# A change to a kernel

A Trainium2 kernel in Tile. Each change is traced through the code before it is run; then its result is given, and at the end why.

## The inputs

From the reference program:

~~~python
D_MODEL = 1024
BATCH = 1
SEQ = 256
DEPTH = 1
CHUNK = 64
N_META = 16
ATT_HEADS = 8
HEAD_DIM = 64
ATT_WIDTH = ATT_HEADS * HEAD_DIM
Q_BLOCK = 128
SSM_WIDTH = D_MODEL // 2
SSM_GROUP = 16
SSM_GROUPS = SSM_WIDTH // SSM_GROUP
SSM_STATE = 64
N_EXPERTS = 32
TOP_K = 4
D_EXPERT = D_MODEL
SWIGLU_LIMIT = 7.0
SWIGLU_ALPHA = 1.702
LN_EPS = 1e-5
DEEPNORM_ALPHA = (2.0 * DEPTH) ** 0.25
DEEPNORM_BETA = (8.0 * DEPTH) ** -0.25
Q_OFF = 0
K_OFF = Q_OFF + ATT_WIDTH
V_OFF = K_OFF + ATT_WIDTH
F_OFF = V_OFF + ATT_WIDTH
U_OFF = F_OFF + ATT_HEADS
GA_OFF = U_OFF + SSM_WIDTH
GB_OFF = GA_OFF + D_MODEL
IN_COLS = GB_OFF + D_MODEL
kernel_name = "hybrid_fox_s5_moe_deepnorm"
~~~

## The kernel

This version passes the check below. Parts that the changes do not touch are left out, as marked.

~~~python
import math
from contextlib import ExitStack
import concourse.bass as bass
import concourse.tile as tile
from concourse import mybir
from concourse.masks import make_identity
from concourse._compat import with_exitstack
F32 = mybir.dt.float32
F32R = mybir.dt.float32r
BF16 = mybir.dt.bfloat16
I32 = mybir.dt.int32
U32 = mybir.dt.uint32
AF = mybir.ActivationFunctionType
ALU = mybir.AluOpType
AX = mybir.AxisListType
PSUM = bass.MemoryType.PSUM
ENG = mybir.EngineType
P = 128
D = 1024
KD = D // P
SEQ = 256
NMETA = 16
T = SEQ + NMETA
NH = 8
DH = 64
NG = 32
NC_ = 16
# ... lines 28 to 34 stand in the diff
M0 = NMETA // 2
TOPK = 4
CAP = 64
EPS = 1e-5
ALPHA = 2.0 ** 0.25
MAGIC = 12582912.0
NEG = -3.0e38
V_OFF, F_OFF, U_OFF, GA_OFF, GB_OFF, IN_COLS = 1024, 1536, 1544, 2056, 3080, 4104
@with_exitstack
def hybrid_trunk_kernel(ctx: ExitStack, tc: tile.TileContext, x, meta, ln_in_g, ln_in_b, w_in, b_f,
                        w_up_a, w_up_b, w_o, a_re, a_im, log_dt, b_re, b_im, c_re, c_im, ssm_d,
                        w_glu, b_glu, ln1_g, ln1_b, w_router, b_router, w_gate, b_gate, w_up, b_up,
                        w_down, b_down, ln2_g, ln2_b, out):
    nc = tc.nc
    V, S, G, TE = nc.vector, nc.scalar, nc.gpsimd, nc.tensor
    def bc(ap, axis, n):
        a = ap.unsqueeze(axis)
        shape = list(a.shape)
        shape[axis] = n
        return a.broadcast_to(shape)
    x2 = x.rearrange("b t d -> (b t) d")
    out2 = out.rearrange("b t d -> (b t) d")
    const = ctx.enter_context(tc.tile_pool(name="const", bufs=1))
    keep = ctx.enter_context(tc.tile_pool(name="keep", bufs=1))
    wA = ctx.enter_context(tc.tile_pool(name="wA", bufs=NWA))
    front, scan, att = ExitStack(), ExitStack(), ExitStack()
    ps = front.enter_context(tc.tile_pool(name="ps", bufs=6, space=PSUM))
    fk = ctx.enter_context(tc.tile_pool(name="fk", bufs=1, side="right"))
    sp = scan.enter_context(tc.tile_pool(name="sp", bufs=1, side="right"))
    psb = scan.enter_context(tc.tile_pool(name="psb", bufs=1, space=PSUM))
    ap_ = att.enter_context(tc.tile_pool(name="ap", bufs=1, side="right"))
    order = ExitStack()
    order.enter_context(tc.manual_schedule(engines={ENG.PE, ENG.SP}))
    def pst(cols, dt=F32, rows=P):
        t = ps.tile([P, 512], F32, name="ps", tag="ps")
        return t[:rows, :cols]
    xall = ap_.tile([P, 2, D], F32, name="xall", tag="pr1")
    xt = [xall[:, i] for i in range(2)]
    mt = ap_.tile([P, D], F32, name="mt", tag="pr0")
    ident = const.tile([P, P], F32, name="ident")
    make_identity(nc, ident)
    R_ARE, R_AIM, R_L1G, R_L1B, R_L2G, R_L2B, NROW = 16, 32, 48, 56, 64, 72, 80
    R_BGLU, R_D, R_BF, NROW2 = 0, 4, 8, 9
    prow0 = sp.tile([P, P], F32, name="prow0", tag="y", bufs=1)
# ... lines 79 to 93 stand in the diff
        nc.sync.dma_start(xt[0][:, n * 512:(n + 1) * 512], x2[0:P, n * 512:(n + 1) * 512])
    nc.sync.dma_start(mt[:NMETA], meta)
# ... lines 96 to 101 stand in the diff
    nc.sync.dma_start(prow[R_L1G:R_L1G + 8], ln1_g.rearrange("l (k p) -> (l k) p", p=P))
# ... lines 103 to 134 stand in the diff
    qA = keep.tile([P, NH, SEQ], F32, name="qA", tag="gate0")
    kA = keep.tile([P, NH, T], F32, name="kA", tag="gate1")
    wrg = keep.tile([P, KD, NE], F32, name="wrg")
    rsum = keep.tile([P, 2 * NE], F32, name="rsum")
    iot = const.tile([P, CAP], F32, name="iot")
    ioe = const.tile([P, NE], F32, name="ioe")
    tri = const.tile([P, P], BF16, name="tri")
    onesb = const.tile([P, P], BF16, name="onesb")
    def rsqrt_steps(y, hv):
        r = hv.shape[0]
        ti = const.tile([P, 1], I32, name="nti", tag="nti", bufs=3)[:r]
        t = const.tile([P, 1], F32, name="nt", tag="nt", bufs=3)[:r]
# ... lines 147 to 152 left out
    def norm_steps(halves_, res, eps=EPS):
        r = halves_[0].shape[0]
        rs, nm, mv = (t_[:r] for t_ in res)
        st = const.tile([P, 2, 6], F32, name="st", tag="st", bufs=3)[:r]
        va = const.tile([P, 1], F32, name="va", tag="va", bufs=3)[:r]
        for c, h_ in enumerate(halves_):
            yield V.bn_stats(st[:, c], h_)
# ... lines 160 to 163 left out
    def norm_tiles():
        return [const.tile([P, n], F32, name=t_, tag=t_, bufs=5) for t_, n in (("rs", 1), ("nm", 1), ("mv", 2))]
    def steps(n, *gens):
        gens = list(gens)
        while gens and n != 0:
            n -= 1
            gens = [g for g in gens if next(g, None) is not None]
# ... lines 171 to 213 stand in the diff
        return S.copy(uT[:, j], project(wu, j, 0, T))
    res = [norm_tiles() for _ in range(3)]
    gens = [norm_steps([t_[:, 0:512], t_[:, 512:]], r_) for t_, r_ in zip(xt, res)]
    sq = sp.tile([NMETA, D], F32, name="sq", tag="E", bufs=2)
    with tc.manual_schedule(engines={ENG.DVE, ENG.Activation, ENG.Pool}):
        for t_ in (wfp, bz, Mz, qA, kA):
            G.memset(t_, 0.0)
        G.tensor_scalar(prow[0:16].rearrange("j (g p) -> j g p", g=2), bc(ldt, 2, NS), 1.0, 1.0,
                        op0=ALU.mult, op1=ALU.mult)
        pp = pst(16)
        TE.transpose(pp, prow0[:16], ident[:16, :16])
        S.copy(pcol0, pp)
        rs_m, nm_m, sm = (t_[:NMETA] for t_ in res[2])
        va_m = const.tile([P, 1], F32, name="va", tag="va", bufs=3)[:NMETA]
        S.activation(sq, mt[:NMETA], AF.Identity, accum_out=sm[:, 0:1])
        steps(4, gens[0])
        V.tensor_scalar_mul(nm_m, sm[:, 0:1], -1.0 / D)
        S.activation(sq, mt[:NMETA], AF.Square, bias=nm_m, accum_out=sm[:, 1:2])
        steps(4, gens[1], gens[0])
        steps(4, gens[0], gens[1])
        V.tensor_scalar(va_m, sm[:, 1:2], 0.5 / D, 0.5 * EPS, op0=ALU.mult, op1=ALU.add)
        g = rsqrt_steps(rs_m, va_m)
# ... lines 236 to 269 stand in the diff
    S.copy(pcol2[:, :NROW2], pp)
    with tc.issue_after(xn.ins):
        mark = u_tile(1)
    with tc.issue_after(mark.ins):
        for i in range(4):
            G.tensor_scalar(wfp[:, :, 32 * i:32 * i + NH], wf, 1.0, 1.0, op0=ALU.mult, op1=ALU.mult)
        G.memset(ones, 1.0)
        G.tensor_scalar(identb, ident, 1.0, 1.0, op0=ALU.mult, op1=ALU.mult)
        G.memset(cmask, 0.0)
        G.affine_select(out=cmask, in_=cmask, compare_op=ALU.is_ge, fill=NEG, base=0,
                        pattern=[[-1, P]], channel_multiplier=1)
        G.iota(iot, pattern=[[1, CAP]], base=1, channel_multiplier=0, allow_small_or_imprecise_dtypes=True)
        G.iota(ioe, pattern=[[1, NE]], base=0, channel_multiplier=0, allow_small_or_imprecise_dtypes=True)
        G.memset(tri, 1.0)
        G.affine_select(out=tri, in_=tri, compare_op=ALU.is_gt, fill=0.0, base=0,
                        pattern=[[1, P]], channel_multiplier=-1)
        G.memset(onesb, 1.0)
    def pt16(name):
        return sp.tile([P, NPAIR], F32, name=name)
    def texp(dst, src, tag):
        a, n, b = (pt16(f"{tag}{i}") for i in range(3))
        ni = sp.tile([P, NPAIR], I32, name=f"{tag}i")
        V.tensor_scalar(a, src, 88.0, -88.0, op0=ALU.min, op1=ALU.max)
# ... lines 293 to 303 left out
        V.tensor_mul(dst, b, ni.bitcast(F32))
    dt_, mag, th = pt16("dt"), pt16("mag"), pt16("th")
    texp(dt_, col(0, 16), "xa")
    V.tensor_mul(mag, col(R_ARE, 16), dt_)
    texp(mag, mag, "xb")
    V.tensor_mul(th, col(R_AIM, 16), dt_)
# ... lines 310 to 312 left out
    pw2 = sp.tile([P, NLEV], F32, name="pw2")
    for i in range(NLEV):
        G.memset(pw2[:, i:i + 1], float(2 ** i))
    def reduce_2pi(dst, src, n):
        V.tensor_scalar(n, src, 1.0 / (2 * math.pi), MAGIC, op0=ALU.mult, op1=ALU.add)
        V.tensor_scalar_add(n, n, -MAGIC)
        V.scalar_tensor_tensor(dst, n, -C1, src, op0=ALU.mult, op1=ALU.add)
        V.scalar_tensor_tensor(dst, n, -C2, dst, op0=ALU.mult, op1=ALU.add)
        V.scalar_tensor_tensor(dst, n, -C3, dst, op0=ALU.mult, op1=ALU.add)
    reduce_2pi(hf, th, nn)
    NW = NLEV * NPAIR
    aw, nw, hw, h2, sn, cs = (sp.tile([P, NW], F32, name=n, tag=t_, bufs=b_) for n, t_, b_ in
# ... lines 325 to 333 left out
        V.scalar_tensor_tensor(sn, sn, c, h2, op0=ALU.add, op1=ALU.mult)
    V.scalar_tensor_tensor(sn, sn, 1.0, hw, op0=ALU.add, op1=ALU.mult)
    V.tensor_scalar_mul(cs, h2, -1.0 / f(14))
    for c in (1.0 / f(12), -1.0 / f(10), 1.0 / f(8), -1.0 / f(6), 1.0 / f(4), -1.0 / f(2)):
        V.scalar_tensor_tensor(cs, cs, c, h2, op0=ALU.add, op1=ALU.mult)
# ... lines 339 to 345 left out
    are, aim = col(R_ARE, 16), col(R_AIM, 16)
# ... lines 347 to 383 left out
        pt = pst(512)
# ... lines 385 to 419 left out
    def scan_b(u):
        q, j0, h = u // 2, 2 * u, u % 2
        for g2 in range(2):
            r = slice(g2 * NS, (g2 + 1) * NS)
            for o in range(2):
                c0 = 32 + 64 * o + 16 * g2
                G.tensor_scalar(bz[r, :, :, c0:c0 + 16], bb[r, 2 * o:2 * o + 2, j0:j0 + 2], 1.0, 1.0,
                                op0=ALU.mult, op1=ALU.mult)
        ux = sp.tile([P, CH], F32, name="ux", tag="ux", bufs=2)
        for o in range(2):
            S.copy(ux[64 * o:64 * o + 64], uT[64 * h:64 * h + 64, q, o::2])
        bT = sp.tile([P, 2, 2, P], F32, name="bT", tag="bT", bufs=2)
        if h == 0:
            Ms[q] = pst(P)
        pt = pst(512)
        for i in range(2):
            for jj in range(2):
                c, c0 = (2 * i + jj) * P, 32 - 32 * jj
                TE.transpose(pt[:, c:c + P], bz[:, i, jj, c0:c0 + P], ident)
        S.copy(bT.rearrange("p a b n -> p (a b n)"), pt)
        for i in range(2):
            for jj in range(2):
                r, j = slice(64 * h + 32 * jj, 64 * h + 32 * jj + 32), j0 + jj
                TE.matmul(Ms[q][r, r], bz[:, i, jj, 96:128], cT[i][:, 32 * j:32 * j + 32], start=i == 0, stop=i == 1,
                          skip_group_check=True)
        if h == 1:
            for r in (slice(32 * j, 32 * j + 32) for j in range(4)):
                S.copy(Mz[r, q % 2, r], Ms[q][r, r])
            Ms[q] = Mz[:, q % 2]
        W = sp.tile([P, 2, 2, CH], F32, name="W", tag="p1", bufs=3)
        Ws[u] = W, bT, ux
    def scan_u(u):
# ... lines 452 to 457 left out
        ec, es = (bc(E[:, i, 2 * h:2 * h + 2], 2, 2) for i in range(2))
        src = pb[:, :, :2 * CH].rearrange("p j (r n) -> p j r n", r=2)
        p2 = sp.tile([P, 2, 2, CH], F32, name="p2", tag="p2", bufs=3)
        V.tensor_mul(W, src, ec)
        V.tensor_mul(p2, src, es)
        G.tensor_add(W[:, :, 0], W[:, :, 0], p2[:, :, 1])
        G.tensor_sub(W[:, :, 1], W[:, :, 1], p2[:, :, 0])
# ... lines 465 to 467 left out
                V.tensor_tensor_scan(W[:, jj, i], mg, W[:, jj, i], 0.0, ALU.mult, ALU.add)
        p2 = sp.tile([P, 2, 2, CH], F32, name="p2", tag="p2", bufs=3)
        V.tensor_mul(p2, W, es)
        V.tensor_mul(W, W, ec)
# ... lines 472 to 479 stand in the diff
            pys[q] = pst(SEQ)
        py = pys[q]
        W = Ws[u][0]
        for o in range(2):
            for i in range(2):
                for jj in range(2):
                    j, r = 2 * u + jj, 64 * h + 32 * jj
                    c_ = cT[i][:, 32 * j:32 * j + 32] if o else cL[i][:, j]
                    TE.matmul(py[r:r + 32, o * P:(o + 1) * P], c_, W[:, jj, i, M0 - 1 + o:M0 - 1 + o + P],
                              start=o == 0 and i == 0, stop=o == 1 and i == 1, skip_group_check=True)
        if h == 1:
            TE.matmul(py[:, :P], Ms[q], uT[:, q, NMETA::2], start=False, stop=True, skip_group_check=True)
            y = sp.tile([P, T], F32, name="y", tag="y", bufs=1)[:, :SEQ]
            ya = sp.tile([P, T], F32, name="ya", tag="ya", bufs=1)[:, :SEQ]
            V.scalar_tensor_tensor(y.rearrange("p (m o) -> p o m", o=2),
                                   uT[:, q, NMETA:].rearrange("p (m o) -> p o m", o=2), col2(R_D + q),
                                   py.rearrange("p (o m) -> p o m", o=2), op0=ALU.mult, op1=ALU.add)
            S.activation(ya, y, AF.Square)
            V.tensor_scalar(ya, ya, 0.044715, 1.0, op0=ALU.mult, op1=ALU.add)
# ... lines 499 to 520 stand in the diff
    V.tensor_scalar_add(fx, pt, col2(R_BF))
    V.scalar_tensor_tensor(fa, fx, -1.0, fx, op0=ALU.mult, op1=ALU.min)
    S.activation(fa, fa, AF.Exp)
    S.activation(fa, fa, AF.Ln, bias=1.0)
    V.scalar_tensor_tensor(fx, fx, 0.0, fa, op0=ALU.min, op1=ALU.subtract)
    V.tensor_tensor_scan(Ft, ones, fx, 0.0, ALU.mult, ALU.add)
    for par, (ba, b2) in enumerate(((64, 96), (0, 32))):
        with tc.issue_after(amark.ins):
            S.copy(kA[b2:b2 + NH, par::2], bc(ident[b2:b2 + NH, b2 + par:b2 + NH:2], 2, T))
            S.copy(qA[ba:ba + NH, par::2], bc(ident[ba:ba + NH, ba + par:ba + NH:2], 2, SEQ))
        S.mul(kA[ba:ba + NH, par::2], bc(Ft[ba:ba + NH], 1, 4), -1.0)
        S.copy(qA[b2:b2 + NH, par::2], bc(Ft[b2:b2 + NH, NMETA:], 1, 4))
    def k_tile(j):
        pt = project(wk, j, 0, T)
        S.copy(kA[0:64, 2 * j], pt[0:64])
        S.copy(kA[64:128, 2 * j + 1], pt[64:128])
    def q_tile(j):
        pt = project(wq, j, NMETA, T)
        S.mul(qA[0:64, 2 * j], pt[0:64], 0.125)
        S.mul(qA[64:128, 2 * j + 1], pt[64:128], 0.125)
    vT = ap_.tile([P, 4, T], F32, name="vT")
    def v_tile(j):
        S.copy(vT[:, j], project(wv, j, 0, T))
    k_tile(0)
# ... lines 545 to 550 stand in the diff
    scan_b(0)
    scan_u(0)
    scan_b(1)
    tables(1)
# ... lines 555 to 560 left out
    wg = [wslice(GA_OFF)]
    pr = [ap_.tile([P, NH, NMETA + (i + 1) * P], F32, name=f"pr{i}", tag=f"pr{i}") for i in range(2)]
    def scores(h):
        for i in range(2):
            n = NMETA + (i + 1) * P
            sc = pst(n)
            TE.matmul(sc, qA[:, h, i * P:(i + 1) * P], kA[:, h, :n], start=True, stop=False)
            TE.matmul(sc[:, n - P:], identb, cmask, start=False, stop=True)
            sm = ap_.tile([P, 3], F32, name="sm", tag="sm", bufs=4)
            V.reduce_max(sm[:, 0:1], sc, AX.X, negate=True)
            S.activation(pr[i][:, h], sc, AF.Exp, bias=sm[:, 0:1], accum_out=sm[:, 1:2])
            V.reciprocal(sm[:, 2:3], sm[:, 1:2])
            S.mul(pr[i][:, h], pr[i][:, h], sm[:, 2:3])
# ... lines 574 to 595 left out
    wg.append(wslice(GA_OFF + 512))
    vmz = ap_.tile([P, 4, P], F32, name="vmz", tag="vmz")
    G.memset(vmz, 0.0)
    for j in range(4):
        for g in range(2):
            h = 2 * j + g
            S.copy(vmz[g * 64:g * 64 + 64, j, 16 * h:16 * h + 16], vT[g * 64:g * 64 + 64, j, 0:NMETA])
    vm = ap_.tile([P, 512], F32, name="vm")
    vn = ap_.tile([P, 2, 512], F32, name="vn", tag="vn")
    for dst, src in ((vm, lambda j: vmz[:, j]), (vn[:, 0], lambda j: vT[:, j, 16:144]),
                     (vn[:, 1], lambda j: vT[:, j, 144:272])):
        pt = pst(512)
        for j in range(4):
            TE.transpose(pt[:, j * P:(j + 1) * P], src(j), ident)
        S.copy(dst, pt)
    scan_u(5)
    scan_b(6)
    pm = ap_.tile([P, SEQ], F32, name="pm")
    pt = pst(SEQ)
    for i in range(2):
        pmc = ap_.tile([P, NH, NMETA], F32, name="pmc", tag="pmc", bufs=2)
# ... lines 617 to 624 stand in the diff
        for g in range(2):
            h = 2 * j + g
            pt = pst(384)
            TE.transpose(pt[:, 0:P], pr[0][:, h, 16:144], ident)
            TE.transpose(pt[:, P:2 * P], pr[1][:, h, 16:144], ident)
            TE.transpose(pt[:, 2 * P:3 * P], pr[1][:, h, 144:272], ident)
            pT = ap_.tile([P, 384], F32, name="pT", tag="pT", bufs=4)
            S.copy(pT, pt)
            pTs.append(pT)
        TE.matmul(pa, vm[:, j * P:(j + 1) * P], pm, start=True, stop=False, skip_group_check=True)
        for g in range(2):
            h = 2 * j + g
            TE.matmul(pa[g * 64:g * 64 + 64], vn[:, 0, h * 64:h * 64 + 64], pTs[g][:, 0:256],
                      start=False, stop=False, skip_group_check=True)
        for g in range(2):
# ... lines 640 to 649 stand in the diff
    scan_b(7)
    values(3)
    att.close()
    moe = ExitStack()
    wC = moe.enter_context(tc.tile_pool(name="wC", bufs=NWC, reuse_waits="tile"))
    pools = {"wA": wA, "wC": wC, "fk": fk, "keep": keep}
# ... lines 656 to 663 stand in the diff
    def expert_load(w, e, qtr, load=True):
# ... lines 665 to 672 stand in the diff
            nc.sync.dma_start(t_, w[0, e, qtr * 256:qtr * 256 + 256].rearrange("(k p) n -> p k n", p=P))
        return t_
    def prefetch(n):
        seq = [(w, e, qtr) for e in range(2) for w in (w_gate, w_up) for qtr in range(4)]
        seq += [(w_down, e, qtr) for qtr in range(4) for e in range(2)]
        for _ in range(n):
            w, e, qtr = seq[nload[0]]
            ready[(w.tensor.name, e, qtr)] = expert_load(w, e, qtr)
    prefetch(2)
    gate = [keep.tile([P, KD, SEQ], F32, name=f"gate{i}", tag=f"gate{i}") for i in range(2)]
    def gate_tile(i, hf_, j):
        S.activation(gate[i][:, 4 * hf_ + j], project(wg[2 * i + hf_], j, NMETA, T), AF.Tanh, scale=0.5)
# ... lines 685 to 690 left out
    wua = slab(w_up_a[0], 4)
    gate_tile(0, 1, 0)
    gate_tile(0, 1, 1)
    scan_out(6)
    gate_tile(0, 1, 2)
# ... lines 696 to 711 stand in the diff
    scan_out(7)
    up_a(2)
    up_a(3)
    wg.append(wslice(GB_OFF + 512))
# ... lines 716 to 719 left out
    wB = moe.enter_context(tc.tile_pool(name="wB", bufs=NWB, reuse_waits="tile"))
    pools["wB"] = wB
    wo = []
    for i in range(4):
        t_ = wB.tile([P, 2048], F32, name="w", tag="w").rearrange("p (k n) -> p k n", n=D)
        nc.sync.dma_start(t_, w_o[0, 256 * i:256 * i + 256].rearrange("(k p) n -> p k n", p=P))
        wo.append(t_)
# ... lines 727 to 734 left out
    wg_ = slab(w_glu[0], 4)
    for j in range(4):
        gate_tile(1, 1, j)
    prefetch(NWB - 4)
# ... lines 739 to 773 stand in the diff
    posm = keep.tile([P, 2, NE], F32, name="posm")
    over = keep.tile([P, 2, NE], F32, name="over")
    norms = [None, None]
    def raw(i):
        with tc.high_priority(offset=HP):
            rs, nm, mv = res_ = norm_tiles()
            g = norm_steps(po[i], res_, EPS / ALPHA ** 2)
            for n in range(2):
                steps(1, g)
                S.copy(z1[:, i, n * 512:n * 512 + 512], po[i][n])
            steps(-1, g)
            nb = mk.tile([P, NE], F32, name="nb", tag="nb")
            V.scalar_tensor_tensor(nb, rsum[:, :NE], nm, rsum[:, NE:], op0=ALU.mult, op1=ALU.add)
        norms[i] = rs, nm, nb
    def normed(i):
        rs, nm, _ = norms[i]
        S.activation(z1[:, i, :512], z1[:, i, :512], AF.Identity, scale=rs, bias=nm)
        V.tensor_scalar(z1[:, i, 512:], z1[:, i, 512:], rs, nm, op0=ALU.mult, op1=ALU.add)
    z1T = [None, None]
    xy = keep.tile([P, 2, KD, P], F32, name="xy", tag="gate0")
    XT = xy[:, 0]
    Ysb = xy[:, 1].rearrange("p k n -> p (k n)")
    def affine(k, out_, in_):
        if k % 2:
            V.tensor_scalar(out_, in_, col(R_L1G + k), col(R_L1B + k), op0=ALU.mult, op1=ALU.add)
        else:
            S.activation(out_, in_, AF.Identity, scale=col(R_L1G + k), bias=col(R_L1B + k))
    def transposed(i):
        z1T[i] = xy[:, 1] if i else fk.tile([P, KD, P], F32, name="z1T", tag="y2T")
        for k4 in range(2):
            pt = pst(512)
            for k in range(4):
                TE.transpose(pt[:, k * P:(k + 1) * P], z1[:, i, (4 * k4 + k) * P:(4 * k4 + k + 1) * P], ident)
            S.copy(z1T[i][:, 4 * k4:4 * k4 + 4].rearrange("p k n -> p (k n)"), pt)
    def route(i):
        pl = pst(NE)
        for k in range(KD):
            TE.matmul(pl, z1T[i][:, k], wrg[:, k], start=k == 0, stop=k == KD - 1)
# ... lines 812 to 817 left out
        with tc.high_priority(offset=HP):
# ... lines 819 to 822 left out
            V.tensor_tensor(oh, bc(ioe, 1, TOPK), bc(f8[:, :TOPK], 2, NE), ALU.is_equal)
            with nc.allow_low_precision(reason="sums of zeros and ones"):
                V.tensor_reduce(maskb[:, i], oh.rearrange("p j e -> p e j"), AX.X, ALU.add)
        return m8, oh
    def positions(i):
        pq = pst(NE)
# ... lines 829 to 832 left out
    def weigh(i, m8, oh):
        wt = mk.tile([P, 8], F32, name="wt", tag="wt")
        V.tensor_scalar_mul(wt[:, 4:5], m8[:, 0:1], -1.0)
        S.activation(wt[:, 0:4], m8[:, 0:4], AF.Exp, bias=wt[:, 4:5], accum_out=wt[:, 5:6])
        V.reciprocal(wt[:, 6:7], wt[:, 5:6])
        V.tensor_scalar_mul(wt[:, 0:4], wt[:, 0:4], wt[:, 6:7])
# ... lines 839 to 853 stand in the diff
            TE.matmul(pts[k // 4][:, (k % 4) * P:(k % 4 + 1) * P], z1[:, i, k * P:(k + 1) * P],
                      sel[:, i].rearrange("p e s -> p (e s)"), start=i == 0 and k % 4 == 0, stop=i == 1,
                      skip_group_check=True)
    def select(sel, p, i0, i1):
        V.tensor_tensor(sel[:, i0:i1], iot.unsqueeze(1).unsqueeze(1).broadcast_to([P, i1 - i0, 2, CAP]),
                        bc(posm[:, i0:i1, 2 * p:2 * p + 2], 3, CAP), ALU.is_equal)
    sel0 = mk.tile([P, 2, 2, CAP], F32, name="sel0", tag="sel0", bufs=1)
# ... lines 861 to 870 stand in the diff
        elif k == 3:
            r0 = route(0)
        elif k == 5:
            positions(0)
# ... lines 875 to 881 stand in the diff
    r1 = route(1)
    positions(1)
    select(sel0, 0, 1, 2)
    gather_mm(pts0, sel0, 1)
    for k in range(KD):
# ... lines 887 to 889 left out
    pq = pst(NE)
    for i in range(2):
        TE.matmul(pq, onesb, maskb[:, i], start=i == 0, stop=i == 1)
    cnt = keep.tile([P, NE + 1], F32, name="cnt")
    cnti = keep.tile([P, NE + 1], I32, name="cnti")
    V.tensor_copy(cnt[:, 0:NE], pq)
    V.reduce_max(cnt[:, NE:NE + 1], cnt[:, 0:NE], AX.X)
    V.tensor_copy(cnti, cnt)
    front.close()
    mp = moe.enter_context(tc.tile_pool(name="mp", bufs=1, side="right", reuse_waits="tile"))
    pg = moe.enter_context(tc.tile_pool(name="pg", bufs=2, space=PSUM, reuse_waits="tile"))
    py_ = moe.enter_context(tc.tile_pool(name="py", bufs=1, space=PSUM, reuse_waits="tile"))
    px = moe.enter_context(tc.tile_pool(name="px", bufs=2, space=PSUM, reuse_waits="tile"))
    ups = fk.tile([P, 2, 512], F32, name="ups", tag="y2T")
    acc = keep.tile([P, 2, D], F32, name="acc", tag="acc")
    def broadcast(r, n):
        pt = px.tile([P, 512], F32, name="px", tag="px")
        for k in range(4):
            TE.matmul(pt[:, k * P:(k + 1) * P], col(r + 4 * n + k).broadcast_to([P, P]), ident,
                      start=k == 0, stop=k == 3, skip_group_check=True)
        return pt
    def residual():
        for n in range(2):
            ns = slice(n * 512, n * 512 + 512)
            pg_, pb_ = broadcast(R_L1G, n), broadcast(R_L1B, n)
            for i in range(2):
                a = acc[:, i, ns]
                V.scalar_tensor_tensor(a, z1[:, i, ns], ALPHA, pg_, op0=ALU.mult, op1=ALU.mult)
                V.scalar_tensor_tensor(a, pb_, ALPHA, a, op0=ALU.mult, op1=ALU.add)
    def weights(p, sel):
        V.tensor_mul(sel, sel, bc(comb[:, :, 2 * p:2 * p + 2], 3, CAP))
        pt = px.tile([P, 512], F32, name="px", tag="px")
        for i in range(2):
            TE.transpose(pt[:, i * P:(i + 1) * P], sel[:, i].rearrange("p e s -> p (e s)"), ident)
        selT = mp.tile([P, SEQ], F32, name="selT", tag="selT", bufs=2)
        S.copy(selT, pt[:, :SEQ])
        return selT
    def gather(p):
        sel = mp.tile([P, 2, 2, CAP], F32, name="sel", tag="sel", bufs=1)
        select(sel, p, 0, 2)
        if p:
# ... lines 931 to 933 left out
            for k in range(KD):
# ... lines 935 to 957 left out
    def activate(e, pgt, put):
        up = ups[:, e % 2]
        V.tensor_scalar_min(pgt, pgt, 7.0)
        S.activation(up, pgt, AF.Sigmoid, scale=1.702)
        V.tensor_mul(up, up, pgt)
        V.tensor_scalar(put, put, 7.0, -7.0, op0=ALU.min, op1=ALU.max)
        V.scalar_tensor_tensor(up, put, 1.0, up, op0=ALU.add, op1=ALU.mult)
        return up
    def act_T(up):
        pt = px.tile([P, 512], F32, name="px", tag="px")
        for j in range(4):
            TE.transpose(pt[:, j * P:(j + 1) * P], up[:, j * P:(j + 1) * P], ident)
        aT = mp.tile([P, 4, 2, CAP], F32, name="aT", tag="aT", bufs=2)
        S.copy(aT.rearrange("p j h s -> p (j h s)"), pt)
        return aT
    def down(p, aTs, between=None):
        Yp = [py_.tile([P, 512], F32, name="Yp", tag=f"Yp{n}") for n in range(2)]
        for qtr in range(4):
# ... lines 976 to 978 left out
            for k, n in ((0, 0), (0, 1), (1, 0), (1, 1)):
                half, j = qtr // 2, 2 * (qtr % 2) + k
                for g in range(2):
                    TE.matmul(Yp[n][64 * g:64 * g + 64], aTs[g][:, j, half],
                              wd[g][:, k, n * 512:n * 512 + 512],
                              start=qtr == 0 and k == 0, stop=qtr == 3 and k == 1, skip_group_check=True)
        V.tensor_copy(Ysb[:, :512], Yp[0])
        S.copy(Ysb[:, 512:], Yp[1])
    def combine(p, selT):
        for i in range(2):
            for n in range(2):
# ... lines 990 to 992 left out
                V.tensor_add(acc[:, i, ns], acc[:, i, ns], pt)
    def down_bias(i):
        pt = px.tile([P, 512], F32, name="px", tag="px")
        bs = slice(2 * NE, 3 * NE)
        TE.matmul(pt[bs, 0:P], comb[:, i], ident, start=True, stop=True)
        cbT = mp.tile([P, SEQ], F32, name="cbT", tag="sel", bufs=1)[:, :P]
        V.tensor_copy(cbT[bs], pt[bs, 0:P])
        for n in range(2):
            pt = px.tile([P, 512], F32, name="px", tag="px")
            ns = slice(n * 512, n * 512 + 512)
            TE.matmul(pt, cbT[bs], bias[bs, ns], start=True, stop=True)
            V.tensor_add(acc[:, i, ns], acc[:, i, ns], pt)
    gb2 = []
    def norm_rows():
        gb2.append(keep.tile([P, 2, D], F32, name="gb2", tag="gate1"))
        for j, r in enumerate((R_L2G, R_L2B)):
            for n in range(2):
                S.copy(gb2[0][:, j, n * 512:n * 512 + 512], broadcast(r, n))
# ... lines 1011 to 1030 left out
    for qtr in range(3):
        for g in range(2):
            e = NE - 2 + g
            ready[w_down.tensor.name, e, qtr] = expert_load(w_down, e, qtr)
    lasts = [expert_load(w_down, NE - 2 + g, 3, load=False) for g in range(2)]
    for k in range(2):
        for g in range(2):
            part_load(lasts[g], w_down, NE - 2 + g, 3, k)
            ready[w_down.tensor.name, NE - 2 + g, 3] = lasts[g]
# ... lines 1040 to 1048 stand in the diff
                TE.transpose(pt[:, i * P:(i + 1) * P], z1[:, i, k * P:(k + 1) * P], ident)
            affine(k, h1Td[:, k], pt[:, :SEQ])
# ... lines 1051 to 1069 stand in the diff
                        pts = []
                        for ws, bb_, r, tag in ((wg_e, br, 0, "pg"), (wu_e, bu, 32, "pu")):
                            pt = pg.tile([P, 512], F32, name=tag, tag=tag)
                            TE.matmul(pt, ones[r:r + 1, 0:P], bb_[:, ns], start=True, stop=False)
                            for k in range(KD):
                                TE.matmul(pt, h1Td[:, k, i * P:(i + 1) * P], ws[k // 2][:, k % 2, ns],
                                          start=False, stop=k == KD - 1)
                            pts.append(pt)
                        V.tensor_scalar_min(a, pts[0], 7.0)
                        S.activation(sg, a, AF.Sigmoid, scale=1.702)
                        V.tensor_mul(sg, sg, a)
                        V.tensor_scalar(a, pts[1], 7.0, -7.0, op0=ALU.min, op1=ALU.max)
                        V.scalar_tensor_tensor(a, a, 1.0, sg, op0=ALU.add, op1=ALU.mult)
                        pt = px.tile([P, 512], F32, name="px", tag="px")
                        for j in range(4):
# ... lines 1085 to 1091 stand in the diff
                        pt = px.tile([P, 512], F32, name="px", tag="px")
                        for k in range(KD):
                            TE.matmul(pt, aT[:, k, i * P:(i + 1) * P], wd_e[k // 2][:, k % 2, ns],
                                      start=k == 0, stop=k == KD - 1)
                        V.scalar_tensor_tensor(acc[:, i, ns], pt, over[:, i, bass.ds(e, 1)], acc[:, i, ns],
                                               op0=ALU.mult, op1=ALU.add)
    with tc.manual_schedule(engines={ENG.PE, ENG.SP, ENG.DVE, ENG.Activation, ENG.Pool}):
        fin = [[pg.tile([P, 512], F32, name=t_, tag=t_) for t_ in ("pg", "pu")] for _ in range(2)]
        def sums(i):
            for n in range(2):
                TE.matmul(fin[i][n], ident, acc[:, i, n * 512:n * 512 + 512], start=True, stop=False)
# ... lines 1103 to 1106 left out
        def store(i, ns):
            (nc.scalar if i else nc.sync).dma_start(out2[i * P:(i + 1) * P, ns], acc[:, i, ns])
        def centred(i, c0, c1):
            ns = slice(c0, c1)
            V.scalar_tensor_tensor(acc[:, i, ns], fin[i][c0 // 512][:, c0 % 512:c0 % 512 + c1 - c0], res[i][2][:, 0:1],
                                   gm[:, ns], op0=ALU.subtract, op1=ALU.mult)
        def shifted(i, c0, c1):
            ns = slice(c0, c1)
            V.scalar_tensor_tensor(acc[:, i, ns], acc[:, i, ns], res[i][0], bt_[:, ns], op0=ALU.mult, op1=ALU.add)
            store(i, ns)
        def on_pool(i, c0, c1):
            ns = slice(c0, c1)
            S.activation(acc[:, i, ns], fin[i][c0 // 512][:, c0 % 512:c0 % 512 + c1 - c0], AF.Identity,
                         scale=res[i][0], bias=res[i][1])
            G.tensor_mul(acc[:, i, ns], acc[:, i, ns], gm[:, ns])
            G.tensor_add(acc[:, i, ns], acc[:, i, ns], bt_[:, ns])
# ... lines 1123 to 1141 left out
_INS = ["x", "meta", "ln_in_g", "ln_in_b", "w_in", "b_f", "w_up_a", "w_up_b", "w_o", "ssm_a_re", "ssm_a_im",
        "ssm_log_dt", "ssm_b_re", "ssm_b_im", "ssm_c_re", "ssm_c_im", "ssm_d", "w_glu", "b_glu", "ln1_g", "ln1_b",
        "w_router", "b_router", "w_gate", "b_gate", "w_up", "b_up", "w_down", "b_down", "ln2_g", "ln2_b"]
_OUTS = [((1, 256, 1024), "float32")]
def kernel(**inputs):
# ... lines 1147 to 1153 left out
    for name in _INS:
        a = _np.ascontiguousarray(inputs[name])
        arrays[f"in_{name}_dram"] = a
        args.append(nc.dram_tensor(f"in_{name}_dram", a.shape, _mybir.dt.from_np(a.dtype), kind="ExternalInput").ap())
    for i, (shape, dtype) in enumerate(_OUTS):
        dt = _mybir.dt.from_np(_np.dtype(dtype))
        args.append(nc.dram_tensor(f"out_{i}_dram", shape, dt, kind="ExternalOutput").ap())
# ... lines 1161 to 1164 left out
~~~

## The check

Each version is built for the chip and then run in the instruction-level simulator with its race detector on. The run must end, and the outputs must be finite and agree with the reference within bounds. A version can fail by a data race, a semaphore race, a deadlock, NaN or inf, wrong values, a read of memory that it has not written, or a refusal by the build. The simulator fills memory that was never written with NaN and refuses most reads of bytes that still belong to an earlier tile. Tile gives a tile its slot at its first write; tiles of one tag take their slots in the order in which the code first writes them, while other ready work may be reordered; a deadlock over slots is found when the kernel is built.

## Change 1, to the kernel above

~~~diff
--- before.py
+++ after.py
@@ -28,7 +28,7 @@
 NS = 64
 NPAIR = NG // 2
 NE = 32
-NWA, NWB, NWC = 4, 7, 4
+NWA, NWB, NWC = 6, 7, 5
 NLEV = 9
 HP = 120
 CH = T // 2
@@ -79,15 +79,15 @@
     prow = sp.tile([P, P], F32, name="prow")
     prow2 = sp.tile([P, P], F32, name="prow2", tag="ya", bufs=1)
     ldt = sp.tile([16, 2], F32, name="ldt")
-    def slab(src, kt, parts=2):
-        n = src.shape[1] // 2
+    def slab(src, kt):
+        n = src.shape[1]
         src = src.rearrange("(k p) n -> p k n", p=P)
-        vs = []
-        for i in range(2):
-            v_ = wA.tile([P, 2048], F32, name="w", tag="w")[:, :kt * n].rearrange("p (k n) -> p k n", n=n)
-            nc.sync.dma_start(v_, src[:, :, i * n:(i + 1) * n])
-            vs.append(v_)
-        return vs
+        nk, ks = 2048 // n, []
+        for k0 in range(0, kt, nk):
+            v_ = wA.tile([P, 2048], F32, name="w", tag="w").rearrange("p (k n) -> p k n", n=n)
+            nc.sync.dma_start(v_, src[:, k0:k0 + nk])
+            ks += [v_[:, k] for k in range(nk)]
+        return ks
     def wslice(c0):
         return slab(w_in[0, :, c0:c0 + 512], KD)
     for n in range(2):
@@ -96,6 +96,7 @@
     nc.sync.dma_start(xt[1], x2[P:2 * P, :])
     nc.sync.dma_start(prow0[0:8], ln_in_g.rearrange("(k p) -> k p", p=P))
     nc.sync.dma_start(prow0[8:16], ln_in_b.rearrange("(k p) -> k p", p=P))
+    wu = wslice(U_OFF)
     nc.sync.dma_start(ldt, log_dt.rearrange("l (j g) -> (l j) g", g=2))
     nc.sync.dma_start(prow[R_ARE:R_ARE + 16], a_re.rearrange("l (j g) p -> (l j) (g p)", g=2))
     nc.sync.dma_start(prow[R_AIM:R_AIM + 16], a_im.rearrange("l (j g) p -> (l j) (g p)", g=2))
@@ -103,32 +104,28 @@
     nc.sync.dma_start(prow[R_L1B:R_L1B + 8], ln1_b.rearrange("l (k p) -> (l k) p", p=P))
     nc.sync.dma_start(prow[R_L2G:R_L2G + 8], ln2_g.rearrange("l (k p) -> (l k) p", p=P))
     nc.sync.dma_start(prow[R_L2B:R_L2B + 8], ln2_b.rearrange("l (k p) -> (l k) p", p=P))
-    wu = wslice(U_OFF)
-    wf = sp.tile([P, KD, NH], F32, name="wf")
-    nc.sync.dma_start(wf, w_in[0, :, F_OFF:U_OFF].rearrange("(k p) n -> p k n", p=P))
     G.memset(prow2[:NROW2], 0.0)
     nc.sync.dma_start(prow2[R_BGLU:R_BGLU + 4], b_glu.rearrange("l (k p) -> (l k) p", p=P))
     nc.sync.dma_start(prow2[R_D:R_D + 4], ssm_d.rearrange("l (q g) c -> (l q) (g c)", g=8))
     nc.sync.dma_start(prow2[R_BF:R_BF + 1].rearrange("o (a b) -> o a b", b=32)[:, :, :NH], bc(b_f, 1, 4))
-    bt = [ap_.tile([P, NPAIR, NC_], F32, name=f"bt{i}", tag="pT", bufs=4) for i in range(2)]
-    for t_, a in zip(bt, (b_re, b_im)):
-        nc.sync.dma_start(t_, a.rearrange("l (j g) p c -> (l g p) j c", g=2))
     ctt = ap_.tile([P, 2, 4, NS], F32, name="ctt", tag="vmz")
     ct = [ctt[:, i] for i in range(2)]
     for t_, a in zip(ct, (c_re, c_im)):
         nc.sync.dma_start(t_, a.rearrange("l (q g) c p -> (l g c) q p", g=8))
+    bt = [ap_.tile([P, NPAIR, NC_], F32, name=f"bt{i}", tag="pT", bufs=4) for i in range(2)]
+    for t_, a in zip(bt, (b_re, b_im)):
+        nc.sync.dma_start(t_, a.rearrange("l (j g) p c -> (l g p) j c", g=2))
+    wf = sp.tile([P, KD, NH], F32, name="wf")
+    nc.sync.dma_start(wf, w_in[0, :, F_OFF:U_OFF].rearrange("(k p) n -> p k n", p=P))
     wk = wslice(512)
+    wq = wslice(0)
     wr = sp.tile([P, KD, NE], F32, name="wr")
     brow = sp.tile([1, NE], F32, name="brow")
-    nc.sync.dma_start(wr, w_router[0].rearrange("(k p) n -> p k n", p=P))
-    nc.sync.dma_start(brow, b_router)
     identb = ap_.tile([P, P], BF16, name="identb")
-    identr = const.tile([P, P], F32R, name="identr")
     cmask = ap_.tile([P, P], BF16, name="cmask")
     ones = const.tile([P, T], F32, name="ones")
     warm = const.tile([P, 1], F32, name="warm")
     S.activation(warm, ident[:, 0:1], AF.Identity)
-    S.copy(identr, ident)
     wfp = ap_.tile([P, KD, P], F32, name="wfp", tag="vn")
     bz = sp.tile([P, 2, 2, 160], F32, name="bz")
     Mz = sp.tile([P, 2, P], F32, name="Mz")
@@ -171,43 +168,15 @@
     pcol0 = sp.tile([P, 16], F32, name="pcol0")
     pcol = keep.tile([P, NROW], F32, name="pcol")
     pcol2 = keep.tile([P, 16], F32, name="pcol2")
-    hTh = fk.tile([P, KD, T], F32R, name="hTh", tag="hTh")
-    hTl = fk.tile([P, KD, T], F32R, name="hTl", tag="hTl")
+    hT = fk.tile([P, KD, T], F32, name="hT", tag="hT")
     def col(r, n=1):
         return pcol[:, r:r + n]
     def col2(r, n=1):
         return pcol2[:, r:r + n]
-    def lo(eng, dst, full, hi):
-        eng.tensor_sub(dst, full, hi.bitcast(F32))
-    whs = fk.tile([P, 4, 512], F32R, name="whs", tag="whs")
-    wls = fk.tile([P, 4, 512], F32R, name="wls", tag="wls")
-    piece = [0]
-    def halves(views, w=P, low=True, hi=()):
-        out = []
-        with tc.high_priority(offset=HP):
-            for v_, eng in views:
-                nk = v_.shape[1]
-                i = piece[0] % 4
-                piece[0] += 1
-                wh, wl = (t_[:, i, :nk * w].rearrange("p (k n) -> p k n", n=w) for t_ in (whs, wls))
-                if eng in hi:
-                    V.tensor_copy(wh, v_)
-                else:
-                    S.copy(wh, v_)
-                if low:
-                    lo(eng, wl, v_, wh)
-                out += [(wh[:, k], wl[:, k]) for k in range(nk)] if low else [(wh, wl)]
-        return out
-    def mm3(pt, lh, ll, rh, rl, first, last):
-        TE.matmul(pt, lh, rh, start=first, stop=False)
-        TE.matmul(pt, lh, rl, start=False, stop=False)
-        TE.matmul(pt, ll, rh, start=False, stop=last)
     def project(w, j, n0, n1):
-        v_ = w[j // 2][:, :, (j % 2) * P:(j % 2 + 1) * P]
-        hl = halves([(v_[:, 0:4], V), (v_[:, 4:8], G)])
         pt = pst(n1 - n0)
         for k in range(KD):
-            mm3(pt, *hl[k], hTh[:, k, n0:n1], hTl[:, k, n0:n1], k == 0, k == KD - 1)
+            TE.matmul(pt, w[k][:, j * P:(j + 1) * P], hT[:, k, n0:n1], start=k == 0, stop=k == KD - 1)
         return pt
     uT = sp.tile([P, 4, T], F32, name="uT")
     def u_tile(j):
@@ -236,34 +205,25 @@
         steps(-1, gens[0], gens[1], g)
         V.tensor_mul(nm_m, nm_m, rs_m)
         xn = S.activation(xt[0], xt[0], AF.Identity, scale=res[0][0], bias=res[0][1])
-        pp = pst(NROW)
-        TE.transpose(pp, prow[:NROW], ident[:NROW, :NROW])
-        V.tensor_copy(pcol, pp)
-        w0 = halves([(wu[0][:, 0:4, 0:P], V), (wu[0][:, 4:8, 0:P], G)], low=False)
         for n in range(2):
             ns = slice(n * 512, n * 512 + 512)
             V.tensor_scalar(xt[1][:, ns], xt[1][:, ns], res[1][0], res[1][1], op0=ALU.mult, op1=ALU.add)
             G.tensor_scalar(mt[:NMETA, ns], mt[:NMETA, ns], res[2][0][:NMETA], res[2][1][:NMETA],
                             op0=ALU.mult, op1=ALU.add)
-        lo(V, w0[0][1], wu[0][:, 0:4, 0:P], w0[0][0])
-        lo(G, w0[1][1], wu[0][:, 4:8, 0:P], w0[1][0])
         for k in range(KD):
             pt = pst(T)
             ks = slice(k * P, (k + 1) * P)
             for i in range(2):
                 TE.transpose(pt[:, NMETA + i * P:NMETA + (i + 1) * P], xt[i][:, ks], ident)
             TE.transpose(pt[:, 0:NMETA], mt[:NMETA, ks], ident[:NMETA, :NMETA])
-            hf_ = sp.tile([P, T], F32, name="hf_", tag="p2", bufs=3)
-            eng = G if k in (1, 3, 5) else V
-            S.activation(hf_, pt, AF.Identity, scale=pcol0[:, k:k + 1], bias=pcol0[:, 8 + k:9 + k])
-            if eng is G:
-                G.tensor_scalar(hTh[:, k], hf_, 1.0, 1.0, op0=ALU.mult, op1=ALU.mult)
+            if k % 2:
+                V.tensor_scalar(hT[:, k], pt, pcol0[:, k:k + 1], pcol0[:, 8 + k:9 + k], op0=ALU.mult, op1=ALU.add)
             else:
-                V.tensor_copy(hTh[:, k], hf_)
-            lo(eng, hTl[:, k], hf_, hTh[:, k])
-        pt = pst(T)
-        for k in range(KD):
-            mm3(pt, *(t_[:, k % 4] for t_ in w0[k // 4]), hTh[:, k], hTl[:, k], k == 0, k == KD - 1)
+                S.activation(hT[:, k], pt, AF.Identity, scale=pcol0[:, k:k + 1], bias=pcol0[:, 8 + k:9 + k])
+        pt = project(wu, 0, 0, T)
+        pp = pst(NROW)
+        TE.transpose(pp, prow[:NROW], ident[:NROW, :NROW])
+        V.tensor_copy(pcol, pp)
         amark = S.copy(uT[:, 0], pt)
     pp = pst(NROW2)
     TE.transpose(pp, prow2[:NROW2], ident[:NROW2, :NROW2])
@@ -472,8 +432,6 @@
         G.tensor_sub(W[:, :, 0, M0 - 1:], W[:, :, 0, M0 - 1:], p2[:, :, 1, M0 - 1:])
         G.tensor_add(W[:, :, 1, M0 - 1:], W[:, :, 1, M0 - 1:], p2[:, :, 0, M0 - 1:])
     y2T = fk.tile([P, 4, SEQ], F32, name="y2T", tag="y2T", bufs=1)
-    y2hl = keep.tile([P, 2, 4, SEQ], F32R, name="y2hl", tag="acc")
-    y2h, y2l = y2hl[:, 0], y2hl[:, 1]
     def scan_out(u):
         q, h = u // 2, u % 2
         if h == 0:
@@ -499,22 +457,10 @@
             V.tensor_mul(ya, ya, y)
             S.activation(ya, ya, AF.Tanh, scale=math.sqrt(2.0 / math.pi))
             V.scalar_tensor_tensor(y2T[:, q], ya, 1.0, y, op0=ALU.add, op1=ALU.mult)
-            S.copy(y2h[:, q], y2T[:, q])
-            lo(G, y2l[:, q], y2T[:, q], y2h[:, q])
     tables(0)
     u_tile(2)
     u_tile(3)
-    wsum = sp.tile([P, 2, NE], F32, name="wsum")
-    G.tensor_mul(wrg, wr, bc(col(R_L1B, KD), 2, NE))
-    V.tensor_reduce(wsum[:, 1], wrg.rearrange("p k n -> p n k"), AX.X, ALU.add)
-    G.tensor_mul(wrg, wr, bc(col(R_L1G, KD), 2, NE))
-    V.tensor_reduce(wsum[:, 0], wrg.rearrange("p k n -> p n k"), AX.X, ALU.add)
-    V.tensor_add(wsum[0:1, 1], wsum[0:1, 1], brow)
-    pt = pst(2 * NE)
-    TE.matmul(pt, ones[:, 0:P], wsum.rearrange("p a n -> p (a n)"), start=True, stop=True)
-    S.copy(rsum, pt)
-    wq = wslice(0)
-    pt = project([wfp], 0, 0, T)
+    pt = project([wfp[:, k] for k in range(KD)], 0, 0, T)
     fx = sp.tile([P, T], F32, name="fx", tag="y", bufs=1)
     fa = sp.tile([P, T], F32, name="fa", tag="ya", bufs=1)
     Ft = ap_.tile([P, T], F32, name="Ft")
@@ -545,6 +491,8 @@
     k_tile(1)
     k_tile(2)
     wv = wslice(V_OFF)
+    nc.sync.dma_start(wr, w_router[0].rearrange("(k p) n -> p k n", p=P))
+    nc.sync.dma_start(brow, b_router)
     k_tile(3)
     q_tile(0)
     q_tile(1)
@@ -617,8 +565,8 @@
         S.copy(pmc, pr[i][:, :, 0:NMETA])
         TE.transpose(pt[:, i * P:(i + 1) * P], pmc.rearrange("p h s -> p (h s)"), ident)
     S.copy(pm, pt)
-    yahl = keep.tile([P, 2, 4, SEQ], F32R, name="yahl", tag="z1")
-    yah, yal = yahl[:, 0], yahl[:, 1]
+    ya_ = keep.tile([P, 2, 4, SEQ], F32, name="ya_", tag="z1")
+    yaT, ybT = ya_[:, 0], ya_[:, 1]
     def values(j):
         pa = pst(SEQ)
         pTs = []
@@ -640,10 +588,18 @@
             h = 2 * j + g
             TE.matmul(pa[g * 64:g * 64 + 64, P:], vn[:, 1, h * 64:h * 64 + 64], pTs[g][:, 256:384],
                       start=False, stop=True, skip_group_check=True)
-        S.mul(yah[:, j], pa, 0.5 / ALPHA)
-        V.scalar_tensor_tensor(yal[:, j], pa, 0.5 / ALPHA, yah[:, j].bitcast(F32), op0=ALU.mult, op1=ALU.subtract)
+        S.mul(yaT[:, j], pa, 0.5 / ALPHA)
     values(0)
     scan_out(4)
+    wsum = sp.tile([P, 2, NE], F32, name="wsum")
+    G.tensor_mul(wrg, wr, bc(col(R_L1B, KD), 2, NE))
+    V.tensor_reduce(wsum[:, 1], wrg.rearrange("p k n -> p n k"), AX.X, ALU.add)
+    G.tensor_mul(wrg, wr, bc(col(R_L1G, KD), 2, NE))
+    V.tensor_reduce(wsum[:, 0], wrg.rearrange("p k n -> p n k"), AX.X, ALU.add)
+    V.tensor_add(wsum[0:1, 1], wsum[0:1, 1], brow)
+    pt = pst(2 * NE)
+    TE.matmul(pt, ones[:, 0:P], wsum.rearrange("p a n -> p (a n)"), start=True, stop=True)
+    S.copy(rsum, pt)
     values(1)
     values(2)
     scan_u(6)
@@ -656,8 +612,14 @@
     ready = {}
     nload = [0]
     slots = [("wC", "w")] * NWC + [("wB", "w")] * (NWB - 4) + [("wA", "w")] * NWA + [("keep", "gate1")]
-    slots += [("wB", "w")] * 4 + [("fk", t_) for t_ in ("whs", "wls", "hTh", "hTl")]
+    slots += [("wB", "w")] * 4 + [("fk", "hT")]
     first = slots[:NWC + NWB + NWA - 3] + [("keep", "acc")] + slots[NWC + NWB + NWA - 3:]
+    def homes():
+        out = list(first)
+        while len(out) < 12 * NE:
+            out += [s_ for s_ in slots if s_ != ("keep", "gate1") or len(out) < 12 * NE - 40]
+        return out[:12 * NE]
+    home = homes()
     def part_load(t_, w, e, qtr, k):
         r = 256 * qtr + 128 * k
         nc.sync.dma_start(t_[:, k], w[0, e, r:r + 128])
@@ -665,8 +627,7 @@
         key = (w.tensor.name, e, qtr)
         if key in ready:
             return ready.pop(key)
-        n = nload[0]
-        pool, tag = first[n] if n < len(first) else slots[(n - len(first)) % len(slots)]
+        pool, tag = home[nload[0]]
         nload[0] += 1
         t_ = pools[pool].tile([P, 2048], F32, name="w", tag=tag).rearrange("p (k n) -> p k n", n=D)
         if load:
@@ -696,16 +657,13 @@
     gate_tile(0, 1, 3)
     wg.append(wslice(GB_OFF))
     prefetch(2)
-    def up(w, yh, yl, d):
-        n = w[0].shape[2] // P
-        v_ = w[d // n][:, :, (d % n) * P:(d % n + 1) * P]
-        hl = halves([(v_, G if d % 2 else V)])
+    def up(w, y, d):
         pt = pst(SEQ)
         for k in range(4):
-            mm3(pt, *hl[k], yh[:, k], yl[:, k], k == 0, k == 3)
+            TE.matmul(pt, w[k][:, d * P:(d + 1) * P], y[:, k], start=k == 0, stop=k == 3)
         return pt
     def up_a(d):
-        pt = up(wua, yah, yal, d)
+        pt = up(wua, yaT, d)
         V.scalar_tensor_tensor(gate[0][:, d], gate[0][:, d], 1.0, pt, op0=ALU.add, op1=ALU.mult)
     up_a(0)
     up_a(1)
@@ -739,35 +697,28 @@
     wub = slab(w_up_b[0], 4)
     bh = mk.tile([P, 4], F32, name="bh")
     V.tensor_scalar_mul(bh, col2(R_BGLU, 4), 0.5)
-    ybh, ybl = yah, yal
     for j in range(4):
-        pt = up(wg_, y2h, y2l, j)
+        pt = up(wg_, y2T, j)
         tg = mk.tile([P, SEQ], F32, name="tg", tag="tg")
         S.activation(tg, pt, AF.Tanh, scale=0.25, bias=bh[:, j:j + 1])
-        V.scalar_tensor_tensor(tg, tg, 1.0, y2T[:, j], op0=ALU.add, op1=ALU.mult)
-        S.copy(ybh[:, j], tg)
-        lo(V, ybl[:, j], tg, ybh[:, j])
+        V.scalar_tensor_tensor(ybT[:, j], tg, 1.0, y2T[:, j], op0=ALU.add, op1=ALU.mult)
     po = [pw.tile([P, 2, 512], F32, name="po", tag="po"), [pst(512), pst(512)]]
     po[0] = [po[0][:, n] for n in range(2)]
     for i in range(2):
         for k in range(KD):
             ts = slice(NMETA + i * P, NMETA + (i + 1) * P)
             pt = po[i][k // 4][:, (k % 4) * P:(k % 4 + 1) * P]
-            for j, h_ in enumerate((hTh, hTl)):
-                TE.matmul(pt, h_[:, k, ts], identr, start=j == 0 and k % 4 == 0, stop=False, skip_group_check=True)
+            TE.matmul(pt, hT[:, k, ts], ident, start=k % 4 == 0, stop=False, skip_group_check=True)
     bias = bp.tile([3 * NE, D], F32, name="bias")
     for j, src in enumerate((b_gate, b_up, b_down)):
         nc.sync.dma_start(bias[NE * j:NE * j + NE], src[0])
-    mTh = fk.tile([P, KD, SEQ], F32R, name="mTh", tag="hTh")
-    mTl = fk.tile([P, KD, SEQ], F32R, name="mTl", tag="hTl")
+    mT = fk.tile([P, KD, SEQ], F32, name="mT", tag="hT")
     prefetch(NWA)
     for d in range(KD):
-        pt = up(wub, ybh, ybl, d)
+        pt = up(wub, ybT, d)
         m2 = mk.tile([P, SEQ], F32, name="m2", tag="m2")
         V.scalar_tensor_tensor(m2, gate[1][:, d], 1.0, pt, op0=ALU.add, op1=ALU.mult)
-        V.scalar_tensor_tensor(m2, m2, 0.125 / ALPHA, gate[0][:, d], op0=ALU.mult, op1=ALU.add)
-        S.copy(mTh[:, d], m2)
-        lo(V, mTl[:, d], m2, mTh[:, d])
+        V.scalar_tensor_tensor(mT[:, d], m2, 0.125 / ALPHA, gate[0][:, d], op0=ALU.mult, op1=ALU.add)
     z1 = keep.tile([P, 2, D], F32, name="z1", tag="z1")
     comb = keep.tile([P, 2, NE], F32, name="comb")
     maskb = keep.tile([P, 2, NE], BF16, name="maskb")
@@ -839,15 +790,12 @@
         V.tensor_mul(oh, oh, bc(wt[:, 0:4], 2, NE))
         V.tensor_reduce(comb[:, i], oh.rearrange("p j e -> p e j"), AX.X, ALU.add)
         V.scalar_tensor_tensor(over[:, i], posm[:, i], float(CAP), comb[:, i], op0=ALU.is_gt, op1=ALU.mult)
-    def mm3_acc(pt, lh, ll, rh, rl, last):
-        TE.matmul(pt, lh, rh, start=False, stop=False, skip_group_check=True)
-        TE.matmul(pt, lh, rl, start=False, stop=False, skip_group_check=True)
-        TE.matmul(pt, ll, rh, start=False, stop=last, skip_group_check=True)
+    def output(i, k):
+        for n in range(2):
+            TE.matmul(po[i][n], mT[:, k, i * P:(i + 1) * P], wo[k // 2][:, k % 2, n * 512:n * 512 + 512],
+                      start=False, stop=k == KD - 1, skip_group_check=True)
     for k in range(KD):
-        v_ = wo[k // 2][:, k % 2].rearrange("p (a n) -> p a n", a=2)
-        hl = halves([(v_[:, 0:1], V), (v_[:, 1:2], G)], w=512)
-        for n in range(2):
-            mm3_acc(po[0][n], mTh[:, k, 0:P], mTl[:, k, 0:P], *hl[n], k == KD - 1)
+        output(0, k)
     raw(0)
     def gather_mm(pts, sel, i):
         for k in range(KD):
@@ -861,10 +809,7 @@
     pts0 = pw.tile([P, 2, 512], F32, name="po", tag="po")
     pts0 = [pts0[:, n] for n in range(2)]
     for k in range(KD):
-        v_ = wo[k // 2][:, k % 2].rearrange("p (a n) -> p a n", a=2)
-        hl = halves([(v_[:, 0:1], V), (v_[:, 1:2], G)], w=512)
-        for n in range(2):
-            mm3_acc(po[1][n], mTh[:, k, P:], mTl[:, k, P:], *hl[n], k == KD - 1)
+        output(1, k)
         if k == 1:
             transposed(0)
             normed(0)
@@ -875,7 +820,7 @@
             select(sel0, 0, 0, 1)
         elif k == 6:
             gather_mm(pts0, sel0, 0)
-    prefetch(2 + 4 + 4)
+    prefetch(len(first) - nload[0])
     raw(1)
     transposed(1)
     normed(1)
@@ -1040,9 +985,14 @@
     order.close()
     anyc = nc.values_load(cnti[0:1, NE:NE + 1], min_val=0, max_val=SEQ)
     with tc.If(anyc > CAP):
-        def slot(pool):
-            return pool.tile([P, 2048], F32, name="w", tag="w")
-        h1Td = slot(wB).rearrange("p (k t) -> p k t", k=KD)
+        free = [s_ for s_ in slots if s_ != ("keep", "gate1")]
+        for s_ in home[-8:]:
+            free.remove(s_)
+        free.sort(key=lambda s_: ("wC", "fk", "wB", "wA").index(s_[0]))
+        def slot(n):
+            pool, tag = free[n]
+            return pools[pool].tile([P, 2048], F32, name="w", tag=tag)
+        h1Td = slot(0).rearrange("p (k t) -> p k t", k=KD)
         for k in range(KD):
             pt = px.tile([P, 512], F32, name="px", tag="px")
             for i in range(2):
@@ -1051,19 +1001,19 @@
         with tc.For_i(0, NE, 1) as e:
             ce = nc.values_load(cnti[0:1, bass.ds(e, 1)], min_val=0, max_val=SEQ)
             with tc.If(ce > CAP):
-                def weights_of(w, pool):
+                def weights_of(w, n):
                     ts = []
                     for qtr in range(4):
-                        ts.append(slot(pool).rearrange("p (k n) -> p k n", n=D))
+                        ts.append(slot(n + qtr).rearrange("p (k n) -> p k n", n=D))
                         nc.sync.dma_start(ts[-1], w[0, bass.ds(e, 1), qtr * 256:qtr * 256 + 256]
                                           .rearrange("o (k p) n -> p (o k) n", p=P))
                     return ts
-                scr = slot(wC)
+                scr = slot(1)
                 a, sg, br, bu = scr[:, 0:512], scr[:, 512:1024], scr[0:1, 1024:], scr[32:33, 1024:]
                 nc.sync.dma_start(br, b_gate[0, bass.ds(e, 1), :])
                 nc.sync.dma_start(bu, b_up[0, bass.ds(e, 1), :])
-                aT = slot(wB).rearrange("p (k t) -> p k t", k=KD)
-                wg_e, wu_e = weights_of(w_gate, wB), weights_of(w_up, wA)
+                aT = slot(2).rearrange("p (k t) -> p k t", k=KD)
+                wg_e, wu_e = weights_of(w_gate, 3), weights_of(w_up, 7)
                 for i in range(2):
                     for n in range(2):
                         ns = slice(n * 512, n * 512 + 512)
@@ -1085,7 +1035,7 @@
                             TE.transpose(pt[:, j * P:(j + 1) * P], a[:, j * P:(j + 1) * P], ident)
                         V.tensor_copy(aT[:, 4 * n:4 * n + 4, i * P:(i + 1) * P],
                                       pt.rearrange("p (k t) -> p k t", k=4))
-                wd_e = weights_of(w_down, wA)
+                wd_e = weights_of(w_down, 7)
                 for i in range(2):
                     for n in range(2):
                         ns = slice(n * 512, n * 512 + 512)
~~~

### Trace

1. The diff in order.
- Constants: `NWA` 4→6, `NWC` 4→5.
- `slab`: K-major tiles instead of two column halves, returning a per-k list.
- Loads on SP: `wu` earlier, `wf` and `bt` later, `wq` earlier, `wr`/`brow` after `wv`.
- `identr`, `hTh/hTl`, `whs/wls`, `halves`, `mm3`, `lo` removed; `hT` (fk, tag `hT`) added; `project` uses one fp32 matmul per k.
- Front block: hT written by S or V straight from PSUM; `pcol` transpose after the projection.
- `y2hl` removed; wsum block moved after `scan_out(4)`.
- `yahl` becomes `ya_`, holding `yaT` and `ybT` (tag `z1`).
- `slots`, `first`, new `home`; `up`, `po`, `mT`, `output`; the last prefetch count.
- Overflow branch: `free` list and `slot(n)`.

2. Shapes of `slab`. For `wslice`, n=512, nk=4, k0=0,4: two tiles, eight views [P,512]. `project` takes `w[k][:, j*P:(j+1)*P]`, j up to 3, inside 512. For `w_up_a`/`w_up_b`, n=1024, nk=2, kt=4: two tiles, four views; `up` reaches d=7, column 1024. For `w_glu`, the four `b_glu` columns imply n=512: one tile, four views. `[wfp[:, k] for k in range(KD)]` with j=0 gives [P,128]. Every operand of these matmuls is F32 on both sides in SBUF, output in PSUM. Closed.

3. Can SP block on a wA slot whose reader on PE needs a later load? With six slots: wu 0,1; wk 2,3; wq 4,5; wv 0,1; wg[0] 2,3; wg[1] 4,5; wua 0,1; wg[2] 2,3; wg[3] 4,5; wg_ 2; wub 3,0.
- wv needs `u_tile(2)` and `u_tile(3)`, both earlier on PE.
- wg[0] needs `k_tile(3)`, earlier; wg[1] needs the q tiles, some in lines left out.
- wg[3] needs `gate_tile(0, 1, 0..3)`, printed earlier.
- wg_ needs the `gate_tile(1, 0, j)` calls, wg[2]'s readers, and wub then needs all `up_a`, since each d now reads every k. The calls for d=4..7 are left out. From `wg_ = slab(w_glu[0], 4)` to the `mT` loop all lines are printed and none of these calls is among them, so those calls had to precede `gate_tile(1, 1, j)` on PE. wg_ is issued on SP just before those gate tiles, and nothing in `up_a` waits for a later load. No cycle.
- wub needs wua and wg[2]; the old wg_ already waited for wg[2]'s readers.

4. Prefetch counts. `slots` is wC×5, wB×3, wA×6, gate1, wB×4, hT = 20. `first` cuts at 5+7+6-3=15, so wC 0–4, wB 5–7, wA 8–13, gate1 14, acc 15, wB 16–19, hT 20: 21 entries. The old numbers were 2+2+3+4+10=21, so no prefetch is hidden. Now 2+2+3+6=13, and the last call loads 8.
- First four: wC. The three at `prefetch(NWB - 4)`: wC, wB, wB; wB is registered by then.
- The six at `prefetch(NWA)`: the third spare wB (wo holds four of seven), then wA slots 1,4,5,2,3. Slot 3 holds wub's first half, so SP waits until `up(wub, ybT, 7)`; PE needs nothing SP would issue later, and the bias DMA stands before. Fine.
- The last eight: wA slot 0, gate1 after the mT loop, acc, wo's four, and hT after `output(1, 7)`. All these readers precede in the code. `seq` has 24 entries, so index 20 is legal.

5. Does acc as index 15 hang? Index 15 is up of expert 1, quarter 3; formerly index 12, quarter 0 of the same matrix. `acc` is first written in `residual`, whose call is left out. It had to follow at least the reader of index 12 on PE, because `residual` broadcasts four px tiles through two buffers. Nothing printed puts it between quarters of one expert, but that call is unseen.

6. `home` to its end. The comprehension sees the length at the start of a pass: 21, 41, ..., 341 are below 344 and add 20, giving 361. From 361 the pass omits gate1: 380, then 399, cut to 384. Last gate1 load: 341+14=355, against 372 before ((372-21)%20=11). `gb2` takes gate1 in `norm_rows`; a place safe after 372 is also after 355. Total loads 12·32=384 match `home`.

7. Which slots hold live weights across the If? The last 8 loads come just before `order.close()`, and no printed line consumes them before the If. In the last passes, 361–379 is wC×5, wB×3, wA×6, wB×4, hT and 380–383 is wC×4. So 376–378 are wB, 379 is hT, 380–383 are wC. Removing these leaves wC×1, wB×4, wA×6 = 11, so n runs 0..10.
- h1Td: wC. With 380–383 live, the fifth buffer, that of 365, is the free one.
- scr, aT, wg_e[0..1]: wB×4. wg_e[2..3], wu_e[0..3]: wA×6.
- wd_e uses entries 7–10, wA again: four of six buffers, freed by the gate and up matmuls before it in the body.
The question whether h1Td can be overwritten in the loop closes: the body allocates nothing in wC. The live wB three plus four make seven. No slot deadlock.

8. Space. Front phase: wA +16 KiB; fk loses 17 KiB (hTh, hTl) and 16 KiB (whs, wls) and gains 8.5 KiB; identr -0.5. Net -9 KiB. Later: wC +8 KiB, net -1 KiB. Tag `acc` stays, sized by the weight and `acc`. Tag `hT` is 8·272·4=8704 bytes, covering the 8192-byte weights. No growth at either peak.

9. Front block. Every column of hT[:, k] is written from pt: 0:16 from mt, 16:272 from xt. k even on S, odd on V; pt rotates through 6 banks, each released by one reader. `project(wu, 0, 0, T)` follows k=7. `pcol` is copied by V before `amark`; its first printed readers, `texp` and after, come later in the code. prow rows 0:16 are written by Pool from ldt, 16:80 by DMAs, all issued before. V and S may read PSUM; no Pool instruction does. Closed.

10. wsum. `wr` and `brow` are now filled after wv, and the only printed readers moved past `scan_out(4)`. The sp pool still lives, since `scan_out(7)` comes later. PSUM at that point: Ms[3] from `scan_b(6)`, pys[2], and one tile for wsum, within six. The V and Pool work before this matmul needs no later PE result. rsum is read in `raw`, far later.

11. Accumulation and reuse. po: `start=k % 4 == 0` clears the written bits of its bank once; k=1..3 overwrite clear columns, then `output` adds with start=False to k=7. The Trainium skill's PSUM page allows exactly this, first_mm only on the first matmul there. mT shares hT's slot; its first write waits for the po matmuls, earlier on PE. yaT and ybT are disjoint halves of `ya_`; z1 reuses them in `raw(0)`, after `up(wub, ybT, ...)`. y2T keeps its factor 2, and `scale=0.25` and `0.125 / ALPHA` are unchanged.

12. Values. The split products become plain fp32 ones, and hi+lo of hT becomes hT itself, so precision does not drop. Hidden uses of `halves`, `lo` or `identr` cannot be seen; every printed one is replaced.

13. Weighing. No certain fault was found. The riskiest new access is h1Td and the overflow tiles beside the pending last eight weights; `for s_ in home[-8:]: free.remove(s_)` closes it with counts 1, 4 and 6. The remaining doubt is a slot deadlock through the left-out call places, first of all that of `residual`. The forecast is a pass.

Verdict before the run: it passes the check (chance of passing: 84 in 100).

### Result

The version passed the check. It also gave the right result on a Trainium2 chip.

## Why change 1 passed

A near version deadlocked:

~~~text
DeadlockException: Deadlock detected!
Tile w_5839 (needed by I-5766, BassTileConditionalBlock from kernel.py::987) is waiting for a slot of tag 'w' (without tag= or offset=, a tile's tag is its name) of pool 'wB' (bufs=7); only 1 of that tag's slots is held (by w_5737), but this control-flow block can't start until as many are free as its body uses.
If the tiles on a line above must be live at the same time, raise bufs= for their tag or give some of them another tag.
  line 1110, in kernel: with _tile.TileContext(nc, schedule_with_timeline_sim=True) as tc:
~~~

From that version to this one:

~~~diff
--- before.py
+++ after.py
@@ -821,5 +821,5 @@
         elif k == 6:
             gather_mm(pts0, sel0, 0)
-    prefetch(NWC + 4)
+    prefetch(len(first) - nload[0])
     raw(1)
     transposed(1)
@@ -989,4 +989,5 @@
         for s_ in home[-8:]:
             free.remove(s_)
+        free.sort(key=lambda s_: ("wC", "fk", "wB", "wA").index(s_[0]))
         def slot(n):
             pool, tag = free[n]
~~~

The weakest place is slot supply for the overflow branch. `home[-8:]` is wB×3, hT, wC×4, so `free` keeps wC×1, wB×4, wA×6.

`free.sort(...)` puts wB before wA. `slot(0)` is wC, `scr`, `aT` and two gate quarters are the four wB tiles, and entries 5 to 10 are wA. Entries 7 to 10 serve `w_up` and then `w_down`, so the body makes 4 wB tiles and 10 wA tiles. The pending eight hold at most 3 of 7 wB slots and no wA slot.

Without the sort, `free` runs wC, wA×6, wB×4. `weights_of(w_up, 7)` and `weights_of(w_down, 7)` then make 8 wB tiles for 7 slots. The message says pool 'wB' (bufs=7) has 1 slot held, by w_5737, and that the block cannot start until as many are free as its body uses. Six were free. That entry rule comes from the message. How it counts reused slots is not printed; likely the demand is capped at bufs, 7 here, since 10 wA tiles over 6 unheld slots pass.

The other differing line, `prefetch(NWC + 4)`, loads 9 instead of 8 but leaves `home` unchanged; its effect alone is not run.

The trace in hindsight. The forecast was right. No count in the trace is found false, but a reason in step 13 falls short. Step 7 decided it: its counts 1, 4 and 6 and the reuse of entries 7 to 10 hold. Step 13 said that the `free.remove(s_)` loop closes the matter with those counts; the near version has the same loop and the same counts and deadlocks. The trace never named `free.sort`, which puts the reused entries in the pool with no pending weights, and it did not use the rule that a block waits at its entry. Step 7's "live wB three" is an upper bound: the near run shows one wB slot held. Steps 3, 5 and 6 leaned on left-out lines, the later `up_a` calls and the places of `residual` and `norm_rows`; the pass settles those doubts about slot deadlock. It also settles the hidden uses of removed names in step 12.

To carry over. When tiles inside a Tile conditional block borrow slots from pools that still hold pending tiles, count every tile the body makes per tag, reuse included, against the slots free at the block's entry. Check which pool the reused entries fall in, since the order of the list decides it.
